# A change to a kernel

A Trainium2 kernel in raw Bass. Each change is traced through the code before it is run; then its result is given, and at the end why.

## The inputs

From the reference program:

~~~python
D_MODEL = 1024
BATCH = 1
SEQ = 256
DEPTH = 2
N_A_LAYERS = DEPTH // 2
N_B_LAYERS = DEPTH - N_A_LAYERS
N_DENSE_LAYERS = (DEPTH + 1) // 2
N_MOE_LAYERS = DEPTH // 2
N_META = 16
RG_BLOCK_WIDTH = 128
D_RNN = (4 * D_MODEL // 3) // RG_BLOCK_WIDTH * RG_BLOCK_WIDTH
N_RG_BLOCKS = D_RNN // RG_BLOCK_WIDTH
CONV_WIDTH = 4
RG_C = 8.0
N_HEADS = D_MODEL // 64
QK_NOPE = 64
QK_ROPE = 32
V_HEAD = 64
KV_LORA = D_MODEL // 4
Q_LORA = 3 * D_MODEL // 8
ROPE_THETA = 10000.0
Q_BLOCK = 128
D_FF = 3 * D_MODEL
N_EXPERTS = 8
TOP_K = 2
E_FF = 7 * D_MODEL // 2
RMS_EPS = 1e-6
kernel_name = "yoco_rglru_mla_moe_hybrid"
~~~

The reference program's inputs, by name, type and shape:

~~~text
x: float32 [1, 256, 1024]
meta_tokens: float32 [16, 1024]
a_pre_norm: float32 [1, 1024]
a_w_in: float32 [1, 1024, 2560]
a_conv_w: float32 [1, 4, 1280]
a_conv_b: float32 [1, 1280]
a_gate_a_w: float32 [1, 10, 128, 128]
a_gate_a_b: float32 [1, 1280]
a_gate_x_w: float32 [1, 10, 128, 128]
a_gate_x_b: float32 [1, 1280]
a_lambda: float32 [1, 1280]
a_w_out: float32 [1, 1280, 1024]
a_post_norm: float32 [1, 1024]
kv_norm: float32 [1024]
kv_w_dkv: float32 [1024, 288]
kv_latent_norm: float32 [256]
kv_w_ukv: float32 [256, 2048]
b_pre_norm: float32 [1, 1024]
b_w_dq: float32 [1, 1024, 384]
b_q_norm: float32 [1, 384]
b_w_uq: float32 [1, 384, 1536]
b_w_o: float32 [1, 1024, 1024]
b_post_norm: float32 [1, 1024]
f_pre_norm: float32 [1, 1024]
f_w_gate_up: float32 [1, 1024, 6144]
f_w_down: float32 [1, 3072, 1024]
f_post_norm: float32 [1, 1024]
m_pre_norm: float32 [1, 1024]
m_router_w: float32 [1, 1024, 8]
m_router_b: float32 [1, 8]
m_w_gate_up: float32 [1, 8, 1024, 7168]
m_w_down: float32 [1, 8, 3584, 1024]
m_post_norm: float32 [1, 1024]
~~~

## The kernel

This version passes the check below. Parts that the changes do not touch are left out, as marked.

~~~python
from contextlib import ExitStack
import numpy as np
import concourse.bass as bass
from concourse import mybir
ALU = mybir.AluOpType
ACT = mybir.ActivationFunctionType
F32 = mybir.dt.float32
F32R = mybir.dt.float32r
I32 = mybir.dt.int32
AX_X = mybir.AxisListType.X
P = 128
D = 1024
KD = D // P
META, SEQ = 16, 256
T = META + SEQ
TB = [(0, 128), (128, 128), (256, 16)]
# ... lines 17 to 21 left out
QK = NOPE + ROPE
# ... lines 23 to 26 left out
NE, TOPK = 8, 2
EF = 3584
NT = 512
# ... lines 30 to 33 left out
RAW, SPLIT = 6, 3
# ... lines 35 to 72 left out
    for half in range(2):
# ... lines 74 to 79 left out
    for half in range(2):
# ... lines 81 to 132 left out
def yoco_kernel(nc, w, params, consts, gain_rows, x_tok, out):
    with ExitStack() as ctx:
        def sb(name, shape, dt=F32, stack=None):
            return (stack or ctx).enter_context(nc.sbuf_tensor(name, shape, dt))
        def sem(name):
            return ctx.enter_context(nc.semaphore(name))
# ... lines 139 to 143 left out
        small = sb("small", [P, 256])
        banks = [ctx.enter_context(nc.psum_tensor(f"bank{i}", [P, 512], F32)) for i in range(8)]
        def pr(name, c=None):
            a, b = PARAM[name]
            return par[:, a:b] if c is None else par[:, a + c:a + c + 1]
# ... lines 149 to 151 left out
        ident, ones, eps = cn("ident"), cn("ones"), pr("eps")
# ... lines 153 to 160 left out
        with ExitStack() as ph:
            x_in = sb("x_in", [P, 3, D], stack=ph)
# ... lines 163 to 175 left out
        with ExitStack() as ph:
# ... lines 177 to 186 left out
            v_tok = sb("v_tok", [P, 3, D], stack=ph)
            qT = sb("qT", [QK, 4, T], stack=ph)
            rope_a = sb("rope_a", [P, T], stack=ph)
            pT = sb("pT", [P, 2, 432], stack=ph)
        s_sb = mix.rearrange("p k n -> p (k n)")[:, 0:3 * 656].rearrange("p (h n) -> p h n", h=3)
        body.close()
        k_temp, rope_b = qT[:, 0, :], cq[:, 0, :]
# ... lines 194 to 201 stand in the diff
        eh_lo = sb("eh_lo", [P, KE, P], F32R)
        e_silu = sb("e_silu", [P, NT])
        e_h = sb("e_h", [P, 2, NT])
        y_exp = sb("y_exp", [P, D])
        sel = sb("sel", [P, 3, P], F32R)
        selT = sb("selT", [P, 3, P])
        grow = sb("grow", [P, D])
        rbias = sb("rbias", [P, NE])
        gw = sb("gw", [P, KD, NE])
# ... lines 211 to 217 stand in the diff
        pe_done = sem("pe_done")
        emptied = {"A": sem("emptied_by_act"), "V": sem("emptied_by_dve")}
        dve_step = sem("dve_step")
        sq_ready, root_taken, norm_f32, act_hi, act_lo, res_scaled, res_done = (
            sem("sq_ready"), sem("root_taken"), sem("norm_f32"), sem("act_hi"), sem("act_lo"), sem("res_scaled"),
            sem("res_done"))
        conv_done, xc_hi_done, xc_lo_done = sem("conv_done"), sem("xc_hi_done"), sem("xc_lo_done")
        lam_abs, lam_exp = sem("lam_abs"), sem("lam_exp")
        loga_ready, a_ready, root_in, root_done, scan_done = (
            sem("loga_ready"), sem("a_ready"), sem("root_in"), sem("root_done"), sem("scan_done"))
        gated, gelu_done = sem("gated"), sem("gelu_done")
        z_f32, z_hi, z_lo = sem("z_f32"), sem("z_hi"), sem("z_lo")
        fhi_done, flo_done = sem("fhi_done"), sem("flo_done")
# ... lines 231 to 238 stand in the diff
            sem("sel_done"), sem("x_hi_done"), sem("x_lo_done"), sem("selT_done"), sem("gate_done"))
# ... lines 240 to 246 stand in the diff
            sem("fin_sum"), sem("fin_std"), sem("fin_done"), sem("out_written"))
        c8 = small[:, 0:RB]
        lt = [small[:, 16 * k + 16:16 * k + 16 + RB] for k in range(6)]
        smax, nbias, rsum, rcp = (small[:, 112 + 16 * k:112 + 16 * k + 9] for k in range(4))
        mss, mrs = small[:, 192:195], small[:, 208:211]
        def rows(a):
# ... lines 253 to 257 left out
        def source(name, j):
            return {
# ... lines 260 to 269 left out
                "ukv": lambda: w_ukv[:, :, D * j:D * j + D],
# ... lines 271 to 278 left out
        step = {}
        block = ctx.enter_context(nc.Block())
        @block.tensor
        def _(pe):
            count = [0]
            def mark(ins, *keys):
                ins.then_inc(pe_done, 1)
                count[0] += 1
                for key in keys:
                    step[key] = count[0]
            def bank_of(name, j):
# ... lines 290 to 292 left out
                return banks[n % BANKS]
# ... lines 294 to 426 left out
            for g in range(4):
                wc = chunk("uq", g)
                for i, (name, m) in enumerate((("qn", 2 * g), ("qn", 2 * g + 1), ("qro", g), ("qsw", g))):
                    columns_tile(name, m, wc, P * i, (cq_hi, cq_lo), KQ, P, *([("chunk", CH[("uq", g)])] if i == 3 else []))
                for h in range(4 * g, 4 * g + 4):
# ... lines 432 to 435 left out
                    for b, (t0, n) in enumerate(TB):
                        ps = bank_of("s", (h, b))
                        mark(nc.tensor.matmul(ps[0:n, 0:SC[b][1]], qT[:, h % 4, t0:t0 + n], kT[:, h, 0:SC[b][1]],
# ... lines 439 to 457 left out
            for half in range(2):
                pe.wait_ge(res_done, RES["bo"] + 4 * half + 4)
                for b, (t0, n) in enumerate(TB):
                    for c in range(4):
                        last = nc.tensor.transpose(banks[2 * b + half][0:n, P * c:P * c + P],
                                                   hT[:, 4 * half + c, t0:t0 + n], ident)
                    mark(last, ("h_tok", b, half))
            pe.wait_ge(gw_done, 1)
            for b, (t0, n) in enumerate(TB):
                for k in range(KD):
                    last = nc.tensor.matmul(banks[6][0:n, NE * b:NE * b + NE], hT[:, k, t0:t0 + n], gw[:, k, :],
                                            start=(k == 0), stop=(k == KD - 1))
            mark(last, "logits")
            pe.wait_ge(assigned, 1)
            a = rt[:, 0, :]
            for b in range(3):
                for bb in range(b + 1):
                    last = nc.tensor.matmul(banks[7][:, NE * b:NE * b + NE], cn("tri") if bb == b else ones,
                                            a[:, NE * bb:NE * bb + NE], start=(bb == 0), stop=(bb == b))
            for bb in range(3):
                last = nc.tensor.matmul(banks[7][:, 3 * NE:4 * NE], ones, a[:, NE * bb:NE * bb + NE],
# ... lines 479 to 495 stand in the diff
            def expert(it):
                def emark(ins, *keys):
                    mark(ins, *(("e",) + key for key in keys))
                def echunk(c):
                    pe.wait_ge(lo_done, it * EC + (NC0 + c + 1))
                    s = (NC0 + c) % SPLIT
                    k = 4 if c < 4 * UT else 2
                    return [x[s][:].rearrange("p (k n) -> p k n", k=k) for x in (w_hi, w_lo)]
                pe.wait_ge(x_hi_done, it + 1)
                pe.wait_ge(x_lo_done, it + 1)
                def turn(j):
# ... lines 507 to 522 stand in the diff
                            c = 4 * j + 2 * g + kh
                            wc = echunk(c)
                            for k in range(4):
                                kk = 4 * kh + k
# ... lines 527 to 536 stand in the diff
                                                    start=(b == 0), stop=(b == 2))
                        emark(last, ("gate",))
                    if d == 3:
                        turn(UT - 1)
                    if d == 5:
                        pe.wait_ge(eh_lo_done, (it + 1) * UT)
                        for b in range(3):
                            last = nc.tensor.transpose(banks[6][:, P * b:P * b + P], sel[:, b, :].bitcast(F32), ident)
                        emark(last, ("selT",))
# ... lines 546 to 552 stand in the diff
                            ff = 2 * d + f
# ... lines 554 to 573 stand in the diff
            at(eng, "tile", TN[(name, j)])
# ... lines 575 to 580 stand in the diff
        def slot_free_in_loop(eng, it, c):
            if c >= SPLIT:
                at_expert(eng, it, "chunk", c - SPLIT)
            else:
                eng.wait_ge(pe_done, it * step["per_expert"] + (step[("e", "chunk", EC + c - SPLIT)] - step["per_expert"]))
        @block.sync
        def _(sp):
            sp.dma_start(con[:], consts).then_inc(in_const, 16)
            for b, (t0, n) in enumerate(TB):
                sp.dma_start(x_in[0:n, b, :], x_tok[t0:t0 + n, :]).then_inc(in_x, 16)
            sp.dma_start(par[:], params).then_inc(in_par, 16)
            for n, (name, j, cols) in enumerate(PLAN):
                if n >= RAW:
                    sp.wait_ge(lo_done, n - RAW + 1)
                src = source(name, j)
                sp.dma_start(raw[n % RAW][:, 0:cols].rearrange("p (k n) -> p k n", k=src.shape[1]), src)\
                    .then_inc(landed[n % RAW], 16)
            def expert_loads(it, e, chunks=EC):
                up = w["m_w_gate_up"][0, bass.ds(e, 1)].rearrange("a (k p) n -> p (a k) n", p=P)
                dn = w["m_w_down"][0, bass.ds(e, 1)].rearrange("a (k p) n -> p (a k) n", p=P)
                for c in range(chunks):
                    slot = (NC0 + c) % RAW
                    sp.wait_ge(lo_done, it * EC + (NC0 + c - RAW + 1))
                    if c < 4 * UT:
                        j, g, kh = c // 4, c // 2 % 2, c % 2
                        src = up[:, 4 * kh:4 * kh + 4, EF * g + NT * j:EF * g + NT * j + NT]
                    else:
                        f = 2 * (c - 4 * UT)
                        src = dn[:, f:f + 2, :]
                    sp.dma_start(raw[slot][:].rearrange("p (k n) -> p k n", k=src.shape[1]), src)\
                        .then_inc(landed[slot], 16)
            with sp.Fori(0, NE) as e:
                expert_loads(e, e)
            sp.wait_ge(rounds_ready, 1)
            rounds = sp.value_load(rounds_i[0:1, 0:1], min_val=1, max_val=3)
            with sp.If(rounds > 1):
                with sp.Fori(1, rounds) as r:
# ... lines 618 to 626 stand in the diff
        def _(pool):
            pool.wait_ge(krope_done, 1)
            at(pool, "tile", TN[("cq", KQ - 1)])
# ... lines 630 to 652 stand in the diff
            def ahead(n):
                while issued[0] <= min(n, NC0 - 1):
                    c = issued[0]
                    name, j, cols = PLAN[c]
                    act.wait_ge(landed[c % RAW], 16 * (c // RAW + 1))
                    slot_free(act, c)
                    src, dst = raw[c % RAW][:, 0:cols], w_hi[c % SPLIT]
                    dst = dst[:, 0:cols] if name not in ("dkr", "uq") else dst[:, :]
                    for d, s in pieces(name, source(name, j).shape[1], src, dst):
                        last = nc.scalar.copy(d, s)
                    last.then_inc(hi_done, 1)
                    issued[0] += 1
            def empty(name, j, dst, func=ACT.Copy, rows=None, **kw):
# ... lines 666 to 668 left out
            def empty_squared(name, m, dst, square):
                ps = at_tile(act, name, m)
                nc.scalar.activation(dst, ps[:, 0:T], ACT.Copy)
                nc.scalar.activation(square, ps[:, 0:T], ACT.Square).then_inc(emptied["A"], 1)
            def squares(after, n):
                for k in range(KD):
                    act.wait_ge(after, n + k + 1)
                    nc.scalar.activation(sq[:, k, :], hT[:, k, :], ACT.Square).then_inc(sq_ready, 1)
            def root(name):
                i, kn = NORM[name], NORMS[NORM[name]][1]
                at(act, "sum", name)
                nc.scalar.activation(rstd[:, i % 2, :], banks[6 + i % 2][:, 0:T], ACT.Sqrt, bias=eps,
                                     scale=1.0 / (kn * P)).then_inc(root_taken, 1)
            def rounded(name, dst, src, kn):
                for k in range(kn):
                    act.wait_ge(norm_f32, NORMED[name] + k + 1)
                    nc.scalar.copy(dst[:, k, 0:T], src[:, k, :]).then_inc(act_hi, 1)
# ... lines 686 to 692 left out
            nc.scalar.activation(lt[2], lt[1], ACT.Exp, scale=-1.0).then_inc(lam_exp, 1)
            for j in range(RB // 2):
# ... lines 695 to 697 left out
                for m in range(2 * j - 2, 2 * j) if j else ():
                    act.wait_ge(conv_done, m + 1)
                    nc.scalar.copy(xc_hi[:, m, :], xc[:, m, :]).then_inc(xc_hi_done, 1)
            for m in (RB - 2, RB - 1):
                act.wait_ge(conv_done, m + 1)
                nc.scalar.copy(xc_hi[:, m, :], xc[:, m, :]).then_inc(xc_hi_done, 1)
# ... lines 704 to 711 left out
            for half in range(2):
# ... lines 713 to 720 left out
                nc.scalar.activation(th, th, ACT.Sqrt, scale=-1.0).then_inc(root_done, 1)
# ... lines 722 to 740 left out
            def f_round(m):
                act.wait_ge(emptied["V"], EMPTIED[TN[("f_u", m)]])
                nc.scalar.copy(hid_hi[:, m, :], f_h[:, m % 4, :]).then_inc(fhi_done, 1)
# ... lines 744 to 777 left out
            for half in range(2):
                ahead(CH[("ukv", half)] + 2)
                for m in range(4 * half, 4 * half + 4):
                    ps = at_tile(act, "kn", m)
                    nc.scalar.copy(kT[0:NOPE, 2 * m, :], ps[0:NOPE, 0:T])
                    nc.scalar.copy(kT[0:NOPE, 2 * m + 1, :], ps[NOPE:P, 0:T]).then_inc(emptied["A"], 1)
                for b, (t0, n) in enumerate(TB):
                    empty("v", (b, half), v_tok[0:n, b, 512 * half:512 * half + 512], rows=slice(0, n))
            for h in range(HEADS + LAG + 2):
                if h < HEADS:
                    if h % 4 == 0:
                        g = h // 4
                        ahead(CH[("uq", g)] + 2)
                        for m in (2 * g, 2 * g + 1):
                            ps = at_tile(act, "qn", m)
                            i = 2 * (m % 2)
                            nc.scalar.copy(qT[0:NOPE, i, :], ps[0:NOPE, 0:T])
                            nc.scalar.copy(qT[0:NOPE, i + 1, :], ps[NOPE:P, 0:T]).then_inc(emptied["A"], 1)
                    act.wait_ge(max_done, h + 1)
                    for b, (t0, n) in enumerate(TB):
                        c, kn = SC[b]
                        i = 3 * (h % 3) + b
                        last = nc.scalar.activation(s_sb[0:n, h % 3, c:c + kn], s_sb[0:n, h % 3, c:c + kn], ACT.Exp,
                                                    bias=nbias[0:n, i:i + 1], scale=QK ** -0.5,
                                                    accum_out=rsum[0:n, i:i + 1])
                    last.then_inc(exp_done, 1)
                if LAG <= h < HEADS + LAG:
                    t = h - LAG
                    ps = at_tile(act, "pt", t)
                    if t >= 2:
                        at(act, "tile", TN[("o", t - 2)])
                    nc.scalar.copy(pT[:, t % 2, 0:416], ps[:, 0:416])
                    nc.scalar.copy(pT[0:META, t % 2, 416:432], ps[0:META, 416:432]).then_inc(emptied["A"], 1)
# ... lines 811 to 814 left out
                if h >= LAG + 3 and h % 2:
                    k = (h - LAG - 3) // 2
                    act.wait_ge(emptied["A"], EMPTIED[TN[("o", 2 * k + 1)]])
                    nc.scalar.copy(u_hi[:, k, :], sq[:, k, :]).then_inc(act_hi, 1)
# ... lines 819 to 822 left out
            def split(it, c, free):
                slot = (NC0 + c) % RAW
                act.wait_ge(landed[slot], it * (16 * EC // RAW) + 16 * ((NC0 + c) // RAW + 1))
                free()
                nc.scalar.copy(w_hi[(NC0 + c) % SPLIT][:], raw[slot][:]).then_inc(hi_done, 1)
            root("bo")
            for c in range(2):
# ... lines 830 to 859 stand in the diff
            def expert(it):
                for c in range(EC):
                    split(it, c + 2, lambda: slot_free_in_loop(act, it, c + 2))
                    if c % 4 == 0 and 1 <= c // 4 <= UT:
                        j = c // 4 - 1
# ... lines 865 to 871 stand in the diff
                        nc.scalar.copy(eh_hi[:, 4 * j:4 * j + 4, :],
                                       banks[6][:, :].rearrange("p (f n) -> p f n", f=4)).then_inc(eh_hi_done, 1)
                    if c == 4 * UT + 6:
                        at_expert(act, it, "selT")
# ... lines 876 to 882 stand in the diff
                for n in range(2):
                    nc.scalar.activation(y_exp[:, NT * n:NT * n + NT], banks[4 + n][:, :], ACT.Copy,
                                         scale=cur[:, 6:7]).then_inc(y_done, 1)
# ... lines 886 to 895 stand in the diff
            act.wait_ge(fin_std, 1)
            nc.scalar.activation(mrs, mss, ACT.Sqrt, bias=eps, scale=1.0 / D).then_inc(fin_std, 1)
        @block.vector
        def _(dve):
            issued = [0]
            steps = [0]
            def link(ins):
                ins.then_inc(dve_step, 1)
                steps[0] += 1
                dve.wait_ge(dve_step, steps[0])
            def ahead(n):
                while issued[0] <= min(n, NC0 - 1):
# ... lines 908 to 912 left out
                    src, hi, lo = raw[c % RAW][:, 0:cols], w_hi[c % SPLIT][:], w_lo[c % SPLIT][:]
                    if not full:
                        hi, lo = hi[:, 0:cols], lo[:, 0:cols]
                    for (d, s), (h, _) in zip(pieces(name, k, src, lo), pieces(name, k, src, hi.bitcast(F32))):
                        last = nc.vector.tensor_tensor(d, s, h, ALU.subtract)
# ... lines 918 to 924 left out
            def scaled(dst, src, gain, k, r):
                return nc.vector.scalar_tensor_tensor(out=dst[:, k, :], in0=src[:, k, :], scalar=pr(gain, k),
                                                      in1=r, op0=ALU.mult, op1=ALU.mult)
            def normalise(parts, r):
                blocks = [(p, k) for p in parts for k in range(p[6])]
                for i in range(len(blocks) + 2):
                    if i < len(blocks):
                        (name, lo, hi, dst, src, gain, _), k = blocks[i]
                        scaled(dst, src, gain, k, r).then_inc(norm_f32, 1)
                    if i >= 2:
                        (name, lo, hi, dst, src, gain, _), k = blocks[i - 2]
                        dve.wait_ge(act_hi, PART[name] + k + 1)
                        nc.vector.tensor_tensor(lo[:, k, 0:T], dst[:, k, :], hi[:, k, 0:T].bitcast(F32),
                                                ALU.subtract).then_inc(act_lo, 1)
# ... lines 939 to 957 left out
            nc.vector.tensor_tensor(lt[1], pr("lam"), lt[0], ALU.max).then_inc(lam_abs, 1)
# ... lines 959 to 976 left out
            def conv(m):
# ... lines 978 to 980 left out
                for k in range(1, CONV):
                    ins = nc.vector.scalar_tensor_tensor(out=xc[:, m, :], in0=xr_gy[:, m, k:k + T],
# ... lines 983 to 1002 left out
            for half in range(2):
                hs = slice(half * HB, half * HB + HB)
                dve.wait_ge(emptied["A"], EMPTIED[TN[("i", half * HB + HB - 1)]])
                nc.vector.tensor_tensor(r_la[:, hs, :], r_la[:, hs, :], c8[:, hs, None].to_broadcast([P, HB, T]),
                                        ALU.mult).then_inc(loga_ready, 1)
                nc.vector.tensor_tensor(ig[:, hs, :], ig[:, hs, :], xc[:, hs, :], ALU.mult).then_inc(gated, 1)
            for half in range(2):
# ... lines 1010 to 1014 left out
                nc.vector.scalar_tensor_tensor(out=th, in0=xc[:, hs, :], scalar=1.0, in1=th, op0=ALU.add,
                                               op1=ALU.mult).then_inc(root_in, 1)
# ... lines 1017 to 1026 left out
            for half in range(2):
                hs = slice(half * HB, half * HB + HB)
                dve.wait_ge(gelu_done, half + 1)
                nc.vector.tensor_tensor(xc[:, hs, :], xc[:, hs, :], xr_gy[:, hs, 0:T], ALU.mult).then_inc(z_f32, 1)
# ... lines 1031 to 1070 left out
            ins = nc.vector.tensor_tensor(k_temp[NOPE:QK, :], ps[0:ROPE, 0:T], cn("sin")[0:ROPE, :], ALU.mult)
# ... lines 1072 to 1082 left out
            nc.vector.memset(banks[6][:, 0:3 * NE], 0.0).then_inc(gw_done, 1)
            nc.vector.memset(cur[:], 0.0)
            dve.wait_ge(krope_copied, 1)
            for h in range(HEADS + LAG + 3):
                if h < HEADS:
                    if h % 4 == 0:
# ... lines 1089 to 1094 left out
                        nc.vector.tensor_tensor(rope_b[:, :], ps[:, 0:T], cn("sin"), ALU.mult)\
                            .then_inc(emptied["V"], 1)
                        dve.wait_ge(emptied["V"], EMPTIED[TN[("qsw", g)]])
                        link(nc.vector.tensor_tensor(rope_a[:, :], rope_a[:, :], rope_b[:, :], ALU.add))
# ... lines 1099 to 1101 left out
                    if h >= 3:
                        at(dve, "tile", TN[("pt", h - 3)])
                    i = 3 * (h % 3)
                    for b, (t0, n) in enumerate(TB):
                        c, kn = SC[b]
                        ps = at_tile(dve, "s", (h, b))
                        nc.vector.tensor_tensor_reduce(s_sb[0:n, h % 3, c:c + kn], ps[0:n, 0:kn],
                                                       cn(f"mask{b}")[0:n, :], 1.0, -3.0e38, ALU.add, ALU.max,
                                                       smax[0:n, i + b:i + b + 1]).then_inc(emptied["V"], 1)
                    dve.wait_ge(emptied["V"], EMPTIED[TN[("s", (h, 2))]])
                    nc.vector.tensor_scalar(nbias[:, i:i + 3], smax[:, i:i + 3], -(QK ** -0.5), None, ALU.mult)\
                        .then_inc(max_done, 1)
                if 1 <= h < HEADS + 1:
# ... lines 1115 to 1118 left out
                    for b, (t0, n) in enumerate(TB):
                        c, kn = SC[b]
                        last = nc.vector.tensor_scalar(s_sb[0:n, t % 3, c:c + kn], s_sb[0:n, t % 3, c:c + kn],
                                                       rcp[0:n, i + b:i + b + 1], None, ALU.mult)
                    last.then_inc(prob_done, 1)
                if h >= LAG + 4 and h % 2 == 0:
                    k = (h - LAG - 4) // 2
                    dve.wait_ge(act_hi, PART["o"] + k + 1)
                    nc.vector.tensor_tensor(u_lo[:, k, :], sq[:, k, :], u_hi[:, k, :].bitcast(F32), ALU.subtract)\
# ... lines 1128 to 1131 left out
            def split(it, c):
                dve.wait_ge(hi_done, it * EC + (NC0 + c + 1))
                s = (NC0 + c) % SPLIT
                nc.vector.tensor_tensor(w_lo[s][:], raw[(NC0 + c) % RAW][:], w_hi[s][:].bitcast(F32), ALU.subtract)\
                    .then_inc(lo_done, 1)
            for c in range(2):
                split(0, c)
            a_, g_, lg, p_, o1, o2, pos, t_ = (rt[:, k, :] for k in range(8))
            cols = rt[:, 9, :]
            m1, i1, m2, i2, s_, t3, c_ = (cols[:, 3 * k:3 * k + 3] for k in range(7))
            def v3(x):
# ... lines 1143 to 1148 stand in the diff
            at(dve, "logits")
            link(nc.vector.tensor_tensor(v3(lg), v3(banks[6][:, 0:3 * NE]), wide(mrs), ALU.mult))
            dve.wait_ge(in_rows, 48)
            link(nc.vector.tensor_tensor(v3(lg), v3(lg), rbias[:, None, :].to_broadcast([P, 3, NE]), ALU.add))
            link(nc.vector.tensor_reduce(m1, v3(lg), AX_X, ALU.max))
            nc.vector.tensor_tensor(v3(lg), v3(lg), wide(m1), ALU.subtract).then_inc(logit_in, 1)
            dve.wait_ge(logit_exp, 1)
            link(nc.vector.tensor_reduce(s_, v3(lg), AX_X, ALU.add))
            link(nc.vector.reciprocal(s_, s_))
            link(nc.vector.tensor_tensor(v3(p_), v3(lg), wide(s_), ALU.mult))
            for m_, i_, o_ in ((m1, i1, o1), (m2, i2, o2)):
                link(nc.vector.tensor_reduce(m_, v3(p_), AX_X, ALU.max))
                link(nc.vector.tensor_tensor(v3(t_), v3(p_), wide(m_), ALU.is_equal))
                link(nc.vector.scalar_tensor_tensor(out=t_, in0=t_, scalar=-float(NE), in1=cn("expert"),
                                                    op0=ALU.mult, op1=ALU.add))
                link(nc.vector.tensor_reduce(i_, v3(t_), AX_X, ALU.min))
                link(nc.vector.tensor_scalar(i_, i_, float(NE), None, ALU.add))
                link(nc.vector.tensor_tensor(v3(o_), v3(cn("expert")), wide(i_), ALU.is_equal))
                link(nc.vector.scalar_tensor_tensor(out=p_, in0=o_, scalar=-2.0, in1=p_, op0=ALU.mult, op1=ALU.add))
            link(nc.vector.tensor_tensor(t_, o1, o2, ALU.add))
            nc.vector.tensor_tensor(v3(a_), v3(t_), wide(cn("valid")), ALU.mult).then_inc(assigned, 1)
            link(nc.vector.tensor_tensor(s_, m1, m2, ALU.add))
            link(nc.vector.reciprocal(s_, s_))
            nc.vector.tensor_tensor(m1, m1, s_, ALU.mult)
            link(nc.vector.tensor_tensor(m2, m2, s_, ALU.mult))
            nc.vector.tensor_tensor(v3(o1), v3(o1), wide(m1), ALU.mult)
            link(nc.vector.tensor_tensor(v3(o2), v3(o2), wide(m2), ALU.mult))
            link(nc.vector.tensor_tensor(g_, o1, o2, ALU.add))
            at(dve, "positions")
            link(nc.vector.scalar_tensor_tensor(out=pos, in0=banks[7][:, 0:3 * NE], scalar=1.0, in1=a_,
                                                op0=ALU.add, op1=ALU.mult))
            link(nc.vector.tensor_scalar(pos, pos, -1.0, None, ALU.add))
            def choose(e, linked):
                for b in range(3):
                    nc.vector.tensor_scalar(cur[:, b:b + 1], v3(pos)[:, b, bass.ds(e, 1)], 0.0, None, ALU.add)
                for b in range(3):
                    ins = nc.vector.tensor_scalar(cur[:, 3 + b:4 + b], v3(g_)[:, b, bass.ds(e, 1)], 0.0, None, ALU.add)
                linked(ins)
                for b in range(3):
                    ins = nc.vector.tensor_scalar(sel[:, b, :], cn("iota"), cur[:, b:b + 1], None, ALU.is_equal)
                ins.then_inc(sel_done, 1)
                for b in range(3):
                    ins = nc.vector.tensor_scalar(v3(pos)[:, b, bass.ds(e, 1)], cur[:, b:b + 1], -float(P), None,
                                                  ALU.add)
                linked(ins)
            choose(0, link)
            link(nc.vector.tensor_reduce(c_[:, 0:1], banks[7][:, 3 * NE:4 * NE], AX_X, ALU.max))
            nc.vector.tensor_scalar(c_[:, 1:2], c_[:, 0:1], float(P), 1.0, ALU.is_gt, ALU.add)
# ... lines 1197 to 1208 stand in the diff
            LINKS = 2
            def expert(it, e):
                done = [0]
                def elink(ins):
                    ins.then_inc(loop_step, 1)
                    done[0] += 1
# ... lines 1215 to 1226 stand in the diff
                        dve.wait_ge(eh_hi_done, it * UT + (j + 1))
                        nc.vector.tensor_tensor(eh_lo[:, 4 * j:4 * j + 4, :],
                                                banks[6][:, :].rearrange("p (f n) -> p f n", f=4),
                                                eh_hi[:, 4 * j:4 * j + 4, :].bitcast(F32), ALU.subtract)\
                            .then_inc(eh_lo_done, 1)
                    if c == 4 * UT + 2:
                        at_expert(dve, it, "gate")
                        nc.vector.tensor_copy(cur[:, 6:7], banks[7][:, 0:1]).then_inc(gate_done, 1)
                    if c == 4 * UT + 6:
# ... lines 1236 to 1256 stand in the diff
            for b, (t0, n) in enumerate(TB):
                link(nc.vector.scalar_tensor_tensor(out=y_acc[0:n, b, :], in0=y_acc[0:n, b, :],
                                                    scalar=mrs[0:n, b:b + 1], in1=grow[0:n, :],
                                                    op0=ALU.mult, op1=ALU.mult))
                nc.vector.tensor_tensor(y_acc[0:n, b, :], y_acc[0:n, b, :], h_tok[0:n, b, :], ALU.add)\
                    .then_inc(fin_done, 1)
_WEIGHTS = ["a_w_in", "a_gate_a_w", "a_gate_x_w", "a_w_out", "kv_w_dkv", "kv_w_ukv", "b_w_dq", "b_w_uq", "b_w_o",
            "f_w_gate_up", "f_w_down", "m_w_gate_up", "m_w_down"]
_VECTORS = {"a_pre": "a_pre_norm", "conv_b": "a_conv_b", "ga_b": "a_gate_a_b", "gx_b": "a_gate_x_b",
            "lam": "a_lambda", "a_post": "a_post_norm", "kv_norm": "kv_norm", "latent": "kv_latent_norm",
            "b_pre": "b_pre_norm", "q_norm": "b_q_norm", "b_post": "b_post_norm", "f_pre": "f_pre_norm",
            "f_post": "f_post_norm", "m_pre": "m_pre_norm"}
def shape_constants():
# ... lines 1270 to 1276 left out
    put("valid", [[float(i < n) for _, n in TB] for i in range(P)])
    put("expert", np.tile(np.arange(NE) + NE, 3)[None, :])
    for b, (t0, n) in enumerate(TB):
        width = CONST[f"mask{b}"][1] - CONST[f"mask{b}"][0]
        put(f"mask{b}", np.where(np.arange(width)[None, :] <= t0 + np.arange(P)[:, None], 0.0, -1.0e30))
    half = ROPE // 2
# ... lines 1283 to 1289 left out
def kernel(**inputs):
# ... lines 1291 to 1299 left out
    put("router_w", x["m_router_w"][0].reshape(KD, P, NE).transpose(1, 0, 2).reshape(P, KD * NE))
    put("eps", EPS)
# ... lines 1302 to 1304 left out
    arrays["gain_rows"] = np.concatenate([x["m_pre_norm"].reshape(1, -1), x["m_post_norm"].reshape(1, -1),
# ... lines 1306 to 1313 left out
~~~

## The check

Each version is built for the chip and then run in the instruction-level simulator with its race detector on. The run must end, and the outputs must be finite and agree with the reference within bounds. A version can fail by a data race, a semaphore race, a deadlock, NaN or inf, wrong values, a read of memory that it has not written, or a refusal by the build. The simulator fills memory that was never written with NaN and refuses most reads of bytes that still belong to an earlier tile. The race detector takes semaphore waits and drains, with what follows from them, as order. Queue order serves between TensorE's matmuls and transposes, except in the row-tile case below; on another engine it does not order a compute instruction's write after an earlier compute instruction's read, whatever the distance. It also counts as data races, when nothing orders them, two engines on one PSUM bank and 32-partition quadrant, reads included; two matmuls from different row tiles of one tiling mode into one bank and quadrant; and two Pool instructions in which different Q7 cores both read or both write the same 16 partitions, the cores being counted from each operand's start partition. A wait on an engine's compute instruction covers its earlier compute instructions. Most reads of SBUF or PSUM bytes last written under another tensor's name are refused, padding included.

## Change 1, to the kernel above

~~~diff
--- before.py
+++ after.py
@@ -194,8 +194,8 @@
         SC = [(0, 128), (128, 256), (384, T)]
         eh_hi = sb("eh_hi", [P, KE, P], F32R)
         h_tok = sb("h_tok", [P, 3, D])
-        u_thi = sb("u_thi", [P, 3, D], F32R)
-        u_tlo = sb("u_tlo", [P, 3, D], F32R)
+        h_thi = sb("h_thi", [P, 3, D], F32R)
+        h_tlo = sb("h_tlo", [P, 3, D], F32R)
         y_acc = sb("y_acc", [P, 3, D])
         x_hi = sb("x_hi", [P, KD, P], F32R)
         x_lo = sb("x_lo", [P, KD, P], F32R)
@@ -211,7 +211,6 @@
         rt = sb("rt", [P, 10, 3 * NE])
         cur = sb("cur", [P, 8])
         rounds_i = sb("rounds_i", [1, 1], I32)
-        m_gain = e_h[:].rearrange("p a n -> p (a n)")
         landed = [sem(f"landed{i}") for i in range(RAW)]
         hi_done, lo_done = sem("hi_done"), sem("lo_done")
         in_const, in_par, in_x, in_rows = sem("in_const"), sem("in_par"), sem("in_x"), sem("in_rows")
@@ -231,8 +230,8 @@
         krope_done, krope_copied, qrope_done = sem("krope_done"), sem("krope_copied"), sem("qrope_done")
         max_done, exp_done, prob_done = sem("max_done"), sem("exp_done"), sem("prob_done")
         gw_done, hsum_done, rstd_t = sem("gw_done"), sem("hsum_done"), sem("h_std_done")
-        u_tok_done, logit_in, logit_exp, assigned = (
-            sem("u_tok_done"), sem("logit_in"), sem("logit_exp"), sem("assigned"))
+        h_lo_done, logit_in, logit_exp, assigned = (
+            sem("h_lo_done"), sem("logit_in"), sem("logit_exp"), sem("assigned"))
         rounds_ready = sem("rounds_ready")
         h_tok_done = sem("h_tok_done")
         sel_done, x_hi_done, x_lo_done, selT_done, gate_done = (
@@ -240,7 +239,7 @@
         silu_done, eh_done, eh_hi_done, eh_lo_done = (
             sem("silu_done"), sem("eh_done"), sem("eh_hi_done"), sem("eh_lo_done"))
         y_done, added = sem("y_done"), sem("added")
-        h_scaled, u_f32_done, u_hi_done = sem("h_scaled"), sem("u_f32_done"), sem("u_hi_done")
+        h_hi_done = sem("h_hi_done")
         pads_zeroed, mrs_done = sem("pads_zeroed"), sem("mrs_done")
         loop_step = sem("loop_step")
         fin_sum, fin_std, fin_done, out_written = (
@@ -479,17 +478,22 @@
                                         start=(bb == 0), stop=(bb == 2))
             mark(last, "positions")
             pe.wait_ge(h_tok_done, 6)
-            def gather(done):
-                for part, src in enumerate((u_thi, u_tlo)):
-                    for k in range(KD):
+            def gather():
+                for b in range(3):
+                    nc.tensor.matmul(banks[7][:, 1:2], sel[:, b, :].bitcast(F32), mrs[:, b:b + 1],
+                                     start=(b == 0), stop=(b == 2))
+                for k in range(KD):
+                    for part, src in enumerate((h_thi, h_tlo)):
                         for b in range(3):
-                            last = nc.tensor.matmul(banks[2 * part + k // 4][:, P * (k % 4):P * (k % 4) + P],
+                            last = nc.tensor.matmul(banks[k // 4][:, P * (k % 4):P * (k % 4) + P],
                                                     src[:, b, P * k:P * k + P], sel[:, b, :],
-                                                    start=(b == 0), stop=(b == 2))
-                    done(last, part)
-            pe.wait_ge(u_tok_done, 3)
+                                                    start=(part == 0 and b == 0), stop=(part == 1 and b == 2))
+                return last
+            def scatter(bank, b, n):
+                return nc.tensor.matmul(bank[:, :], selT[:, b, :], y_exp[:, NT * n:NT * n + NT], start=True, stop=True)
+            pe.wait_ge(h_lo_done, 3)
             pe.wait_ge(sel_done, 1)
-            gather(lambda last, part: mark(last, ("first_x", part)))
+            mark(gather(), "first_x")
             pe.wait_ge(rounds_ready, 1)
             rounds = pe.value_load(rounds_i[0:1, 0:1], min_val=1, max_val=3)
             base = step["loop"] = count[0]
@@ -507,16 +511,12 @@
                     pe.wait_ge(eh_done, it * UT + (j + 1))
                     if j:
                         pe.wait_ge(eh_lo_done, it * UT + j)
-                    else:
-                        pe.wait_ge(added, it * 6 + 1)
                     for f in range(4):
                         last = nc.tensor.transpose(banks[6][:, P * f:P * f + P], e_h[:, j % 2, P * f:P * f + P], ident)
                     emark(last, ("turned", j))
                 for j in range(UT):
                     if j >= 2:
                         pe.wait_ge(eh_done, it * UT + (j - 1))
-                    if j == 1:
-                        pe.wait_ge(added, it * 6 + 1)
                     for g in range(2):
                         ps = banks[2 * (j % 2) + g]
                         for kh in range(2):
@@ -527,10 +527,18 @@
                                 last = product(ps[:, :], (x_hi[:, kk, :], x_lo[:, kk, :]), [x[:, k, :] for x in wc],
                                                kk == 0, kk == KD - 1)
                             emark(last, ("chunk", c), *([("up", j)] if g and kh else []))
+                            if c < 6:
+                                pe.wait_ge(selT_done, it + 1)
+                                pe.wait_ge(y_done, it * 2 + (2 if c >= 2 else 1))
+                                if c >= 3:
+                                    pe.wait_ge(added, it * 6 + (c - 1))
+                                emark(scatter(banks[(7, 4, 5)[c % 3]], c % 3, c // 3), ("scattered", c))
                     if j:
                         turn(j - 1)
                 for d in range(KE // 2):
                     wc = echunk(4 * UT + d)
+                    if d == 0:
+                        pe.wait_ge(added, it * 6 + 7)
                     if d == 1:
                         for b in range(3):
                             last = nc.tensor.matmul(banks[7][:, 0:1], sel[:, b, :].bitcast(F32), cur[:, 3 + b:4 + b],
@@ -546,7 +554,7 @@
                     if d == 9:
                         pe.wait_ge(sel_done, it + 2)
                         pe.wait_ge(eh_done, (it + 1) * UT)
-                        gather(lambda last, part: emark(last, ("x", part)))
+                        emark(gather(), ("x",))
                     pe.wait_ge(eh_lo_done, it * UT + ((2 * d + 1) // 4 + 1))
                     for n in range(2):
                         for f in range(2):
@@ -554,20 +562,16 @@
                             last = product(banks[4 + n][:, :], (eh_hi[:, ff, :], eh_lo[:, ff, :]),
                                            [x[:, f, NT * n:NT * n + NT] for x in wc], ff == 0, ff == KE - 1)
                     emark(last, ("chunk", 4 * UT + d))
-                pe.wait_ge(selT_done, it + 1)
-                for n in range(2):
-                    pe.wait_ge(y_done, it * 2 + (n + 1))
-                    if n == 0:
-                        pe.wait_ge(x_lo_done, it + 2)
-                    for b in range(3):
-                        i = 3 * n + b
-                        last = nc.tensor.matmul(banks[(6, 7, 2, 3, 4, 5)[i]][:, :], selT[:, b, :],
-                                                y_exp[:, NT * n:NT * n + NT], start=True, stop=True)
-                        emark(last, ("scattered", i))
             with pe.Fori(0, rounds) as r:
                 with pe.Fori(0, NE) as e:
                     expert(r * NE + e)
             step["per_expert"] = count[0] - base
+            last_it = rounds * NE
+            pe.wait_ge(selT_done, last_it + 1)
+            pe.wait_ge(y_done, last_it * 2 + 2)
+            pe.wait_ge(x_lo_done, last_it + 1)
+            for i in range(6):
+                mark(scatter(banks[(7, 6, 5, 4, 3, 2)[i]], i // 2, i % 2), ("last_scattered", i))
         def at(eng, *key):
             eng.wait_ge(pe_done, step[key if len(key) > 1 else key[0]])
         def at_tile(eng, name, j):
@@ -575,6 +579,8 @@
             return banks[TN[(name, j)] % BANKS]
         def at_expert(eng, it, *key):
             eng.wait_ge(pe_done, it * step["per_expert"] + step[("e",) + key])
+        def at_last(eng, rounds, i):
+            eng.wait_ge(pe_done, rounds * (NE * step["per_expert"]) + (step[("last_scattered", i)] - step["per_expert"]))
         def slot_free(eng, n):
             if n >= SPLIT:
                 at(eng, "chunk", n - SPLIT)
@@ -618,9 +624,11 @@
                     with sp.Fori(0, NE) as e:
                         expert_loads(r * NE + e, e)
             expert_loads(rounds * NE, 0, 2)
+            sp.wait_ge(fin_done, 1)
+            sp.dma_start(out[0:P - META, :], y_acc[META:P, 0, :]).then_inc(out_written, 16)
+            sp.wait_ge(fin_done, 2)
+            sp.dma_start(out[P - META:2 * P - META, :], y_acc[:, 1, :]).then_inc(out_written, 16)
             sp.wait_ge(fin_done, 3)
-            sp.dma_start(out[0:P - META, :], y_acc[META:P, 0, :]).then_inc(out_written, 16)
-            sp.dma_start(out[P - META:2 * P - META, :], y_acc[:, 1, :]).then_inc(out_written, 16)
             sp.dma_start(out[2 * P - META:SEQ, :], y_acc[0:META, 2, :]).then_inc(out_written, 16)
             sp.wait_ge(out_written, 48)
         @block.gpsimd
@@ -630,23 +638,18 @@
             nc.gpsimd.tensor_copy(kT[NOPE:QK, :, :], rope_a[NOPE:QK, None, :].to_broadcast([ROPE, HEADS, T]))\
                 .then_inc(krope_copied, 1)
             pool.wait_ge(res_done, RES["bo"] + 1)
-            pool.dma_start(m_gain, gain_rows[0:1, 0:D].to_broadcast([P, D])).then_inc(in_rows, 16)
             pool.dma_start(grow[:], gain_rows[0:1, D:2 * D].to_broadcast([P, D])).then_inc(in_rows, 16)
             pool.dma_start(rbias[:], gain_rows[0:1, 2 * D:2 * D + NE].to_broadcast([P, NE])).then_inc(in_rows, 16)
+            nc.gpsimd.memset(selT[:], 0.0).then_inc(selT_done, 1)
+            nc.gpsimd.memset(y_exp[:], 0.0).then_inc(y_done, 2)
             pool.wait_ge(res_done, RES["bo"] + KD)
-            nc.gpsimd.memset(u_thi[:, 2, :].bitcast(F32), 0.0)
-            nc.gpsimd.memset(u_tlo[:, 2, :].bitcast(F32), 0.0).then_inc(pads_zeroed, 1)
-            pool.wait_ge(in_rows, 48)
+            nc.gpsimd.memset(h_thi[:, 2, :].bitcast(F32), 0.0)
+            nc.gpsimd.memset(h_tlo[:, 2, :].bitcast(F32), 0.0).then_inc(pads_zeroed, 1)
+            nc.gpsimd.memset(y_acc[:], 0.0).then_inc(added, 1)
             for b, (t0, n) in enumerate(TB):
-                pool.wait_ge(h_scaled, b + 1)
-                nc.gpsimd.tensor_tensor(y_acc[0:n, b, :], y_acc[0:n, b, :], m_gain[0:n, :], ALU.mult)\
-                    .then_inc(u_f32_done, 1)
-            for b, (t0, n) in enumerate(TB):
-                pool.wait_ge(u_hi_done, b + 1)
-                nc.gpsimd.tensor_tensor(u_tlo[0:n, b, :], y_acc[0:n, b, :], u_thi[0:n, b, :].bitcast(F32),
-                                        ALU.subtract).then_inc(u_tok_done, 1)
-            pool.wait_ge(u_tok_done, 3)
-            nc.gpsimd.memset(y_acc[:], 0.0).then_inc(added, 1)
+                pool.wait_ge(h_hi_done, b + 1)
+                nc.gpsimd.tensor_tensor(h_tlo[0:n, b, :], h_tok[0:n, b, :], h_thi[0:n, b, :].bitcast(F32),
+                                        ALU.subtract).then_inc(h_lo_done, 1)
         @block.scalar
         def _(act):
             issued = [0]
@@ -830,30 +833,25 @@
                 split(0, c, lambda: slot_free(act, NC0 + c))
             for half in range(2):
                 for b, (t0, n) in enumerate(TB):
-                    at(act, "h_tok", b, half)
-                    nc.scalar.copy(h_tok[0:n, b, 512 * half:512 * half + 512], banks[2 * b + half][0:n, :])\
-                        .then_inc(h_tok_done, 1)
-            act.wait_ge(h_tok_done, 6)
+                    i, c = 3 * half + b, 512 * half
+                    act.wait_ge(h_tok_done, i + 1)
+                    nc.scalar.activation(e_h[0:n, half, :], h_tok[0:n, b, c:c + 512], ACT.Square,
+                                         accum_out=small[0:n, 220 + 2 * b + half:221 + 2 * b + half])\
+                        .then_inc(hsum_done, 1)
+                    act.wait_ge(hsum_done, i + 1)
+            act.wait_ge(hsum_done, 7)
+            nc.scalar.activation(mrs, mss, ACT.Sqrt, bias=eps, scale=1.0 / D).then_inc(rstd_t, 1)
+            act.wait_ge(pads_zeroed, 1)
             for b, (t0, n) in enumerate(TB):
-                nc.scalar.activation(y_acc[0:n, b, :], h_tok[0:n, b, :], ACT.Square,
-                                     accum_out=mss[0:n, b:b + 1]).then_inc(hsum_done, 1)
-            act.wait_ge(hsum_done, 3)
-            nc.scalar.activation(mrs, mss, ACT.Sqrt, bias=eps, scale=1.0 / D).then_inc(rstd_t, 1)
-            act.wait_ge(mrs_done, 1)
-            for b, (t0, n) in enumerate(TB):
-                nc.scalar.activation(y_acc[0:n, b, :], h_tok[0:n, b, :], ACT.Copy, scale=mrs[0:n, b:b + 1])\
-                    .then_inc(h_scaled, 1)
+                nc.scalar.copy(h_thi[0:n, b, :], h_tok[0:n, b, :]).then_inc(h_hi_done, 1)
             act.wait_ge(logit_in, 1)
             nc.scalar.activation(rt[:, 2, :], rt[:, 2, :], ACT.Exp).then_inc(logit_exp, 1)
-            act.wait_ge(pads_zeroed, 1)
-            for b, (t0, n) in enumerate(TB):
-                act.wait_ge(u_f32_done, b + 1)
-                nc.scalar.copy(u_thi[0:n, b, :], y_acc[0:n, b, :]).then_inc(u_hi_done, 1)
             def take_x():
-                xf = x_hi[:].rearrange("p k n -> p (k n)")
-                nc.scalar.copy(xf[:, 0:512], banks[0][:, :])
-                nc.scalar.copy(xf[:, 512:1024], banks[1][:, :]).then_inc(x_hi_done, 1)
-            at(act, "first_x", 0)
+                for k in range(KD):
+                    last = nc.scalar.activation(x_hi[:, k, :], banks[k // 4][:, P * (k % 4):P * (k % 4) + P], ACT.Copy,
+                                                scale=pr("m_pre", k))
+                last.then_inc(x_hi_done, 1)
+            at(act, "first_x")
             take_x()
             act.wait_ge(rounds_ready, 1)
             rounds = act.value_load(rounds_i[0:1, 0:1], min_val=1, max_val=3)
@@ -865,7 +863,8 @@
                         at_expert(act, it, "up", j)
                         if j:
                             act.wait_ge(eh_done, it * UT + j)
-                        nc.scalar.activation(e_silu[:], banks[2 * (j % 2)][:, :], ACT.Silu).then_inc(silu_done, 1)
+                        nc.scalar.activation(e_silu[:], banks[2 * (j % 2)][:, :], ACT.Silu,
+                                             scale=cur[:, 7:8]).then_inc(silu_done, 1)
                     if c % 4 == 0 and 2 <= c // 4 <= UT + 1:
                         j = c // 4 - 2
                         at_expert(act, it, "turned", j)
@@ -876,7 +875,7 @@
                         nc.scalar.copy(selT[:], banks[6][:, 0:3 * P].rearrange("p (b n) -> p b n", b=3))\
                             .then_inc(selT_done, 1)
                     if c == 4 * UT + 10:
-                        at_expert(act, it, "x", 0)
+                        at_expert(act, it, "x")
                         take_x()
                 at_expert(act, it, "chunk", EC - 1)
                 act.wait_ge(gate_done, it + 1)
@@ -886,10 +885,10 @@
             with act.Fori(0, rounds) as r:
                 with act.Fori(0, NE) as e:
                     expert(r * NE + e)
-            act.wait_ge(added, rounds * (NE * 6) + 1)
             for b, (t0, n) in enumerate(TB):
                 for half in range(2):
                     i = 2 * b + half
+                    act.wait_ge(added, rounds * (NE * 6) + (i + 2))
                     nc.scalar.activation(e_h[0:n, half, :], y_acc[0:n, b, 512 * half:512 * half + 512],
                                          ACT.Square, accum_out=small[0:n, 220 + i:221 + i]).then_inc(fin_sum, 1)
                     act.wait_ge(fin_sum, i + 1)
@@ -1143,6 +1142,14 @@
                 return x.rearrange("p (b e) -> p b e", b=3)
             def wide(x):
                 return x[:, :, None].to_broadcast([P, 3, NE])
+            for half in range(2):
+                for b, (t0, n) in enumerate(TB):
+                    at(dve, "h_tok", b, half)
+                    nc.vector.tensor_copy(h_tok[0:n, b, 512 * half:512 * half + 512], banks[2 * b + half][0:n, :])\
+                        .then_inc(h_tok_done, 1)
+            halves = small[:, 220:226].rearrange("p (b h) -> p b h", h=2)
+            dve.wait_ge(hsum_done, 6)
+            nc.vector.tensor_reduce(mss, halves, AX_X, ALU.add).then_inc(hsum_done, 1)
             dve.wait_ge(rstd_t, 1)
             nc.vector.reciprocal(mrs, mrs).then_inc(mrs_done, 1)
             dve.wait_ge(mrs_done, 1)
@@ -1197,12 +1204,16 @@
             link(nc.vector.tensor_scalar(c_[:, 2:3], c_[:, 0:1], 2.0 * P, None, ALU.is_gt))
             link(nc.vector.tensor_tensor(c_[:, 1:2], c_[:, 1:2], c_[:, 2:3], ALU.add))
             nc.vector.tensor_copy(rounds_i[0:1, 0:1], c_[0:1, 1:2]).then_inc(rounds_ready, 1)
-            def take_x():
-                xf = x_lo[:].rearrange("p k n -> p (k n)")
-                nc.vector.tensor_copy(xf[:, 0:512], banks[2][:, :])
-                nc.vector.tensor_copy(xf[:, 512:1024], banks[3][:, :]).then_inc(x_lo_done, 1)
-            at(dve, "first_x", 1)
-            take_x()
+            def take_x(n):
+                dve.wait_ge(x_hi_done, n)
+                nc.vector.tensor_copy(cur[:, 7:8], banks[7][:, 1:2])
+                for k in range(KD):
+                    last = nc.vector.scalar_tensor_tensor(
+                        out=x_lo[:, k, :], in0=banks[k // 4][:, P * (k % 4):P * (k % 4) + P], scalar=pr("m_pre", k),
+                        in1=x_hi[:, k, :].bitcast(F32), op0=ALU.mult, op1=ALU.subtract)
+                last.then_inc(x_lo_done, 1)
+            at(dve, "first_x")
+            take_x(1)
             dve.wait_ge(added, 1)
             dve.wait_ge(rounds_ready, 1)
             rounds = dve.value_load(rounds_i[0:1, 0:1], min_val=1, max_val=3)
@@ -1215,12 +1226,18 @@
                     dve.wait_ge(loop_step, it * LINKS + done[0])
                 for c in range(EC):
                     split(it, c + 2)
+                    if 2 <= c < 8:
+                        i = c - 2
+                        at_expert(dve, it, "scattered", i)
+                        y = y_acc[:, i % 3, NT * (i // 3):NT * (i // 3) + NT]
+                        nc.vector.tensor_tensor(y, y, banks[(7, 4, 5)[i % 3]][:, :], ALU.add).then_inc(added, 1)
                     if c % 4 == 0 and 1 <= c // 4 <= UT:
                         j = c // 4 - 1
                         dve.wait_ge(silu_done, it * UT + (j + 1))
                         if j >= 2:
                             at_expert(dve, it, "turned", j - 2)
-                        nc.vector.tensor_tensor(e_h[:, j % 2, :], banks[2 * (j % 2) + 1][:, :], e_silu[:], ALU.mult)\
+                        nc.vector.scalar_tensor_tensor(out=e_h[:, j % 2, :], in0=banks[2 * (j % 2) + 1][:, :],
+                                                       scalar=cur[:, 7:8], in1=e_silu[:], op0=ALU.mult, op1=ALU.mult)\
                             .then_inc(eh_done, 1)
                     if c % 4 == 0 and 2 <= c // 4 <= UT + 1:
                         j = c // 4 - 2
@@ -1236,21 +1253,17 @@
                         at_expert(dve, it, "selT")
                         choose((e + 1) % NE, elink)
                     if c == 4 * UT + 10:
-                        at_expert(dve, it, "x", 1)
-                        take_x()
-                for n in range(2):
-                    for b in range(3):
-                        i = 3 * n + b
-                        at_expert(dve, it, "scattered", i)
-                        y = y_acc[:, b, NT * n:NT * n + NT]
-                        nc.vector.tensor_tensor(y, y, banks[(6, 7, 2, 3, 4, 5)[i]][:, :], ALU.add)\
-                            .then_inc(added, 1)
+                        at_expert(dve, it, "x")
+                        take_x(it + 2)
                 assert done[0] == LINKS
             with dve.Fori(0, rounds) as r:
                 with dve.Fori(0, NE) as e:
                     expert(r * NE + e, e)
+            for i in range(6):
+                at_last(dve, rounds, i)
+                y = y_acc[:, i // 2, NT * (i % 2):NT * (i % 2) + NT]
+                nc.vector.tensor_tensor(y, y, banks[(7, 6, 5, 4, 3, 2)[i]][:, :], ALU.add).then_inc(added, 1)
             dve.wait_ge(fin_sum, 6)
-            halves = small[:, 220:226].rearrange("p (b h) -> p b h", h=2)
             nc.vector.tensor_reduce(mss, halves, AX_X, ALU.add).then_inc(fin_std, 1)
             dve.wait_ge(fin_std, 2)
             link(nc.vector.reciprocal(mrs, mrs))
~~~

### Trace

1. The hunks in order.
 - u_thi/u_tlo are renamed h_thi/h_tlo and now hold raw h. m_gain is dropped. Semaphores become h_lo_done and h_hi_done.
 - PE `gather` now writes `banks[7][:, 1:2]` from sel and mrs, then banks 0 and 1 with the hi and lo parts in one group. One key, "first_x" or "x".
 - PE `turn` and the j == 1 `added` waits go. Scatters move to chunks 0 to 5 of the next expert, in banks 7, 4, 5. `d == 0` waits on added.
 - After the loops, six last scatters go to banks 7 to 2, with a new `at_last`.
 - SP stores each output block as it finishes.
 - Pool memsets selT, y_exp and y_acc, and computes h_tlo.
 - ACT takes halves of squares, then h_thi and x_hi with gain m_pre. Silu takes `scale=cur[:, 7:8]`.
 - DVE copies h_tok, reduces halves, computes x_lo, copies the gathered rstd to cur column 7, and adds scatters at c = 2 to 7 and after the loops.

2. h_tok and the sums. PE marks ("h_tok", b, half); DVE waits on it, copies and increments h_tok_done. ACT waits for `i + 1` with i = 3*half + b, the same order as DVE's loops. It squares into e_h and columns 220 + 2b + half. Each square is followed by a wait on hsum_done i+1. DVE waits for 6, reduces `halves` into mss and makes it 7; ACT waits for 7. Rows 16 to 127 of columns 224 and 225 are not written here. Their initial fill would be in left-out lines; the removed code likewise took Sqrt of all mss rows and the final reduce reads these columns, so nothing printed shows a fault. This chain holds.

3. mrs. ACT writes the root, DVE the reciprocal with mrs_done, all before choose(0). PE reads mrs after sel_done 1, which covers the earlier DVE reciprocal. The final ACT Sqrt into mrs comes after at_expert "x" of the last expert, so it is behind the last gather. Closed.

4. h_thi and h_tlo. Pool memsets both block-2 pads and increments pads_zeroed. ACT waits for it, then copies and increments h_hi_done b+1. Pool waits for that before writing h_tlo. So Pool's own overlapping writes are ordered through ACT. PE waits for h_lo_done 3. Closed.

5. First gather: which banks are still in use by another engine? PE order is
 `mark(last, "positions")`, `pe.wait_ge(h_tok_done, 6)`, `pe.wait_ge(h_lo_done, 3)`, `pe.wait_ge(sel_done, 1)`, then `nc.tensor.matmul(banks[7][:, 1:2], ...)` three times. For banks 0 and 1, the h_tok_done 6 wait covers DVE's reads. For bank 7, DVE reads after "positions" are:
 (a) `pos, in0=banks[7][:, 0:3 * NE]`, linked, before choose(0), so covered by sel_done 1;
 (b) `link(nc.vector.tensor_reduce(c_[:, 0:1], banks[7][:, 3 * NE:4 * NE], AX_X, ALU.max))`, which stands after choose(0).
 Inside choose, `ins.then_inc(sel_done, 1)` is followed by three pos updates and a linked wait, and only then comes (b).

6. Question: does anything order (b) against the gather's bank-7 matmuls? sel_done reaches 1 before (b) issues. h_lo_done comes from Pool after ACT's h_hi_done, which ACT increments ahead of its logit_in wait; neither needs (b). h_tok_done is earlier still. The PE wait that would cover (b) is `pe.wait_ge(rounds_ready, 1)`, but it follows `mark(gather(), "first_x")`. In the other direction, DVE waits `at(dve, "first_x")` only after (b). So (b), on columns 24 to 31, and the matmuls on column 1 are unordered in bank 7, across all four quadrants. The columns differ, but the Trainium skill's PSUM page says a TensorE write and a VectorE read in one bank and quadrant collide whatever the columns. The old gather wrote banks 0 to 3 only, so this access is new.

7. x and cur at the first trip. DVE take_x(1) waits for x_hi_done 1, copies bank 7 column 1 to cur column 7, and writes x_lo; ACT's reads of banks 0 and 1 are finished by then. PE waits for x_hi_done and x_lo_done it+1 before chunk 0, so Silu's read of cur[:, 7:8] after "up" is ordered. Closed.

8. In-loop gather at d == 9. The gate column of bank 7 is read by DVE at c = 4*UT+2, before choose at 4*UT+6, whose sel_done it+2 PE awaits. Rewriting cur column 7: DVE waits at "x", which PE reaches after eh_done (it+1)*UT, so DVE's eh reads are ordered; ACT's Silu precedes its x_hi_done. Closed, and unlike step 5 no later bank-7 read is loose.

9. Scatters, it = 0. Pool gives selT_done 1, y_done 2, added 1. c = 0 waits y_done 1, c = 2 waits 2. c = 3 waits added 2, DVE's add of scatter 0 from bank 7. c = 5 waits 4, the add of scatter 2 from bank 5. d = 0 waits 7, all six adds, before banks 4 and 5 begin the down product and bank 7 the gate. A middle expert, it = 3: c = 3 waits 20 = 1 + 18 + 1. Right. DVE adds scatter i at c = i+2, after split c+2; PE needs only earlier adds, so no cycle appears.

10. Last scatters. y_done 2*last_it+2 and selT_done last_it+1 match. x_lo_done last_it+1 covers DVE's bank 7 and banks 0 and 1 reads; banks 2 and 3 were read before eh_done, bank 6 by the selT and eh copies. The ("chunk", EC-1) mark is now the iteration's last, so at_last gives loop end plus i+1. ACT's final waits on added i+2 match blocks i//2 and halves i%2. Closed.

11. Weighing: step 6 is found on every schedule by a detector that goes by semaphore order, because the only joining wait is after the access. It occurs before the expert loop, so it is met before anything later. No deadlock or wrong index was found. The forecast is a data race: the PE gather's `banks[7][:, 1:2]` against the DVE reduce of `banks[7][:, 3 * NE:4 * NE]`.

Verdict before the run: it fails with a data race (chance of passing: 4 in 100).

### Result

The version deadlocked.

~~~text
DeadlockException: Deadlock detected!
simulate(): machine quiescent with 61 timeline(s) still parked — deadlock:
  core 0 I-3901: parked on SemWait { wait: SyncWait { sync_type: semaphore, id: 152, ant_name: Some("assigned"), wait_mode: sem_ge_imm, wait_value: Some(1), wait_reg: None }, receive_overhead_ns: 29 }
  core 0 I-6710: parked on SemWait { wait: SyncWait { sync_type: semaphore, id: 150, ant_name: Some("logit_in"), wait_mode: sem_ge_imm, wait_value: Some(1), wait_reg: None }, receive_overhead_ns: 8 }
[cut]
~~~

## Trying a fix

The message is cut; its two printed lines show waits for "assigned" 1 and "logit_in" 1. DVE raises both, "logit_in" first. Before it, DVE executes `dve.wait_ge(in_rows, 48)`. Change 1 deleted Pool's `m_gain` load, so the printed code leaves only the `grow` and `rbias` loads: 2 * 16 = 32. DVE stops there, ACT stays at `logit_in`, and PE stays at `assigned`. The deletion without a new count set this off; an increment of in_rows in a left-out line is unlikely, since three loads made 48 before. The wait has to ask for 32, which still covers both loads. The race of step 6 lies behind this stop. It needs PE to pass `rounds_ready` before the first gather, because that increment follows DVE's linked bank-7 reduce.

~~~diff
--- before.py
+++ after.py
@@ -494,6 +494,6 @@
             pe.wait_ge(h_lo_done, 3)
             pe.wait_ge(sel_done, 1)
+            pe.wait_ge(rounds_ready, 1)
             mark(gather(), "first_x")
-            pe.wait_ge(rounds_ready, 1)
             rounds = pe.value_load(rounds_i[0:1, 0:1], min_val=1, max_val=3)
             base = step["loop"] = count[0]
@@ -1156,5 +1156,5 @@
             at(dve, "logits")
             link(nc.vector.tensor_tensor(v3(lg), v3(banks[6][:, 0:3 * NE]), wide(mrs), ALU.mult))
-            dve.wait_ge(in_rows, 48)
+            dve.wait_ge(in_rows, 32)
             link(nc.vector.tensor_tensor(v3(lg), v3(lg), rbias[:, None, :].to_broadcast([P, 3, NE]), ALU.add))
             link(nc.vector.tensor_reduce(m1, v3(lg), AX_X, ALU.max))
~~~

The two remaining loads bring in_rows to exactly 32, so DVE reaches logit_in and assigned. The moved PE wait orders the bank-7 reduce before the gather. It adds no cycle, since DVE raises rounds_ready before it waits for "first_x", and no pe_done count changes. The remaining risk is a fault in the expert loop or in memory shared with left-out phases, such as Pool's early memsets of selT and y_exp. The traced loop counts hold, so a pass is likelier. Chance of passing: 80 in 100.

The patched version passed the check.

The run confirms that the patched version completes and agrees with the reference; it was not run on a chip. The patch cures the missing count. The moved `rounds_ready` wait orders the bank 7 reduce before the gather, but no run tested that hunk alone. It also holds the first gather until DVE has written the round count; issuing the reduce before `choose(0, link)` would let `sel_done` order it instead. The remark on left-out increments was a guess.

## Why change 1 failed

A wait for at least a count can be met only if the increments on its semaphore add up to at least that count. The Trainium skill's DMA page adds that only the full 16 per DMA means that the data has landed, so the wait must ask for both loads in full. Before the change, the third load made 48 reachable.

A chip would hang too, since the awaited value exceeds the sum of the increments that the program makes on `in_rows`.

The trace in hindsight. No step counted `in_rows`. Step 1 noted "m_gain is dropped" but did not list the 16 that went with it, nor Pool's deleted `pool.wait_ge(in_rows, 48)`. The unchanged DVE wait stands as context outside the hunks. Counting the `.then_inc(in_rows, 16)` lines left on Pool settles the case before a run.

Step 11's "No deadlock or wrong index was found" missed this stall, and its ranking is wrong: the stall comes before "positions", hence before the bank 7 pair.

Step 6's second fault stands on the code: the reduce of `banks[7][:, 3 * NE:4 * NE]` follows the `sel_done` increment, and no PE wait before the gather covers it. No run reported it, because the first run stopped earlier.

Step 7 holds: `take_x(1)` writes `cur[:, 7:8]` after `x_hi_done`, and ACT's Silu, which reads it, is ordered by `x_lo_done` through PE, as the step says.

To carry over. When a change removes a DMA or another producer, recount every increment left on its semaphore and compare the total with every wait on it, including waits outside the hunks and on other engines.
